# A transformer layer: mixed self-attention, cross attention and a gated FFN

A Trainium2 kernel in Tile, and a series of changes to it. Each change is traced through the code, then its result is given.

The kernel runs one long list of `steps` in Python order. Almost every step issues matmuls on TensorE, and spawned generators then add ScalarE and VectorE work, often a set number of steps later, as `WAIT` states. Weights arrive by DMA, most of them in `raw` tiles, and are split into a high and a low part, mostly in a ring of nine `hl` tiles; a weight product sums high by high, high by low and low by high. Most of the FFN's gate and up products are formed in groups from seven block products, whose accumulators X, Y and Z live in named PSUM banks. PSUM is dealt out as four S banks, three B banks and one C bank, each a tag with one slot, so a bank's next tile waits until every access to the earlier one is done.

## The inputs

The reference program's inputs, by name, type and shape:

~~~text
x: float32 [1, 256, 1024]
mem: float32 [1, 256, 1024]
g_pre_mix: float32 [1, 1024]
w_in: float32 [1, 1024, 3072]
w_out: float32 [1, 1024, 1024]
g_post_mix: float32 [1, 1024]
g_pre_cross: float32 [1, 1024]
g_mem: float32 [1, 1024]
w_cq: float32 [1, 1024, 1024]
w_ckv: float32 [1, 1024, 2048]
w_co: float32 [1, 1024, 1024]
g_post_cross: float32 [1, 1024]
g_pre_ffn: float32 [1, 1024]
w_gate_up: float32 [1, 1024, 5632]
w_down: float32 [1, 2816, 1024]
g_post_ffn: float32 [1, 1024]
~~~

## The kernel

This version passes the check below. Parts that the changes do not touch are left out, as marked.

~~~python
from contextlib import ExitStack
import concourse.bass as bass
import concourse.tile as tile
from concourse import mybir
from concourse._compat import with_exitstack
F32 = mybir.dt.float32
F32R = mybir.dt.float32r
BF16 = mybir.dt.bfloat16
AF = mybir.ActivationFunctionType
ALU = mybir.AluOpType
AX = mybir.AxisListType
P = 128
D = 1024
EPS = 1e-6
MOBA_HEADS = 8
RET_HEADS = 4
CROSS_HEADS = 4
RING = 9
RAW = 6
FFN_Q = 64
HOMES = {0: ('kT', 'qv', None, ''), 1: ('ret', 'qv', None, ''), 2: ('qv', 'kT', 'ret', '21'), 3: ('qv', 'kT', 'ret', '21'), 4: ('kT', 'qv', 'ret', '12')}
SEVEN = tuple(HOMES)
ON_CHIP = (3, 4, 2, 1)
HOME_LOADS = "late-pool"
USE = '0:1 1:1 0:2 1:2 r20 r21 0:5 0:6 0:3 0:7 0:4 1:5 d20 1:6 d0 1:3 d1 1:7 d2 1:4 d21 2:1 d3 2:2 d4 2:5 2:6 2:3 2:7 d5 2:4 3:1 d7 3:2 d9 d6 d8 3:5 3:6 3:3 3:7 d10 3:4 d11 d12 d13 d14 4:1 4:5 4:2 4:6 4:3 4:7 d15 4:4'.split()
SPLIT = '0:1 1:1 0:2 1:2 r20 r21 0:5 0:6 0:3 0:7 0:4 1:5 d20 1:6 d0 1:3 d1 1:7 d2 1:4 d21 2:1 d3 2:2 d4 2:5 2:6 2:3 2:7 d5 2:4 3:1 d7 3:2 d9 d6 d8 3:5 3:6 3:3 3:7 d10 3:4 d11 d12 d13 d14 4:1 4:5 4:2 4:6 4:3 4:7 d15 4:4'.split()
LEAD = 4
DOWN_END = (16, 17, 18, 19)
FIRST_OUT = (0, 512, 768, 1024)
LAST_OUT = (0, 768, 1024)
ROW_TILES = tuple(int(what[1:]) for what in USE if what[0] == "r")
ROWS_AT = FFN_Q
SEVEN_AT = ROWS_AT + 2 * len(ROW_TILES)
DOWN_AT = SEVEN_AT + 8 * len(SEVEN)
WAIT = {
    "cpb0": 2, "cpb1": 1, "cpv0": 7, "cpv1": 1, "cu0": 3, "cu1": 4, "ex_c0": 2, "ex_c1": 1, "ex_m00": 0,
    "ex_m10": 0, "ex_m11": 5, "f0_0": 8, "f0_1": 5, "g_add": 1, "g_silu": 5, "gate0": 3, "gate1": 6,
    "gp1": 5, "gp2": 0, "k_add": 0, "k_hl": 3, "lag": 2, "ret": 9, "low": 6, "mq": 0, "mb": 0, "mrow": 4, "ms": 21, "mst": 5,
    "nm_c0": 6, "nm_c1": 7, "nm_m00": 5, "nm_m10": 5, "nm_m11": 5, "pace": 58, "pv1": 2, "q_hl": 1, "ro0": 7,
    "ro1": 8, "rope_k0": 4, "rope_k1": 10, "rope_q0": 5, "rope_q1": 8, "rope_r0": 4, "rope_r1": 9, "rs": 0,
    "sc_c0": 0, "sc_c1": 0, "u0": 4, "u1": 3, "u2": 2, "u_add": 4, "u_mul": 4, "u_hl": 4, "xa_cross0": 0, "xa_cross1": 1,
    "xa_mix0": 8, "xa_mix1": 4, "near": 18, "now": 5, "sum": 3, "ts": 0, "ts0": 1, "ts1": 1, "s_silu": 4, "s_t0": 4, "s_mul": 1, "s_t1": 1, "xd": 4, "xh_cross0": 1, "xh_cross1": 1, "xh_mix0": 2, "xh_mix1": 2, "xn0": 2, "xn1": 2, "hold0": 1, "hold": 2, "hold_low": 3,
    "xs": 11, "fg0": 4, "fg1": 0, "xw_cross0": 4, "xw_cross1": 3, "xw_mix0": 4, "xw_mix1": 0,
}
WARM = 9
EARLY = 4
C_ID, C_MASK, C_MCOS, C_MSIN, C_RCOS, C_RSIN, C_DEC, C_END = 0, 128, 384, 416, 448, 576, 704, 1728
@with_exitstack
def tile_hybrid_layer(
    ctx: ExitStack,
    tc: tile.TileContext,
# ... lines 52 to 59 left out
):
    nc = tc.nc
    ctx.enter_context(tc.manual_schedule())
    cpool = ctx.enter_context(tc.tile_pool(name="cpool", bufs=1))
    hlp = ctx.enter_context(tc.tile_pool(name="hlp", bufs=RING))
    rawp = ctx.enter_context(tc.tile_pool(name="rawp", bufs=RAW))
    stp = ctx.enter_context(tc.tile_pool(name="stp", bufs=1))
    t2k = ctx.enter_context(tc.tile_pool(name="t2k", bufs=7))
    p4 = ctx.enter_context(tc.tile_pool(name="p4", bufs=2))
    pt4 = ctx.enter_context(tc.tile_pool(name="pt4", bufs=3))
    actp = ctx.enter_context(tc.tile_pool(name="actp", bufs=1))
    sm = ctx.enter_context(tc.tile_pool(name="sm", bufs=12))
    psS = ctx.enter_context(tc.tile_pool(name="psS", bufs=1, space=bass.MemoryType.PSUM))
    psB = ctx.enter_context(tc.tile_pool(name="psB", bufs=1, space=bass.MemoryType.PSUM))
    psC = ctx.enter_context(tc.tile_pool(name="psC", bufs=1, space=bass.MemoryType.PSUM))
    def tok(t):
        return slice(t * P, (t + 1) * P)
    def tmp2k(name):
        return t2k.tile([P, 512], F32, tag="t2k", name=name)
    def small(name):
        return sm.tile([P, 8], F32, tag="sm", name=name)
    turn = [0, 0]
    def accS(name, slot=None):
        if slot is None:
            slot = turn[0]
            turn[0] = (slot + 1) % 4
        return psS.tile([P, 512], F32, tag=f"S{slot}", name=name)
    def accB(name, slot=None):
        if slot is None:
            slot = turn[1]
            turn[1] = (slot + 1) % 3
        return psB.tile([P, 512], F32, tag=f"B{slot}", name=name)
    def home_bank(g, name):
        if g == 0 and name != "Z":
            return accS(f"{name.lower()}{g}", {"X": 2, "Y": 3}[name])
        return accB(f"{name.lower()}{g}", {"X": 0, "Z": 2 if g == 1 else 1, "Y": 2}[name])
    def accC(name):
        return psC.tile([P, 4, P], F32, tag="C", name=name)
    cst = cpool.tile([P, C_DEC], F32, tag="cst", name="cst")
    xg = cpool.tile([P, 288], F32, tag="xg", name="xg")
    gp = xg[:, 0:32].rearrange("p (g k) -> p g k", g=4)
    x_sb = cpool.tile([P, 2, D], F32, tag="x", name="x_sb")
    junk = cpool.tile([P, D], BF16, tag="junk", name="junk")
    mhalf = cpool.tile([P, 8], F32, tag="mhalf", name="mhalf")
    ident = cst[:, C_ID:C_ID + P]
# ... lines 105 to 108 left out
    T = {}
    rstd = {}
    emitted = set()
    def need(*keys):
        missing = [k for k in keys if k not in emitted]
        assert not missing, missing
    def st_tile(name, tag):
        T[f"{name}_k"] = stp.tile([P, 8, 512], F32R, tag=tag, name=name)
        T[name] = T[f"{name}_k"].rearrange("p k (s m) -> p s k m", s=2)
    raws, hls = {}, {}
    items = [("w", q) for q in range(FFN_Q)]
    queue = []
    sums = {}
    def load_home(engine, g, home, part, w):
        if part == 0:
            sums[(g, home)] = actp.tile([P, 2, D], F32, tag=home, name=f"sum_{home}{g}")
        engine.dma_start(sums[(g, home)][:, part, :], weights[w])
    def load_weight():
        if not queue:
            return
        free = ("oT", 7, 1) in emitted
        q = queue.pop(next(n for n, q in enumerate(queue) if free or items[q][0] == "w"))
        kind, w = items[q][:2]
        if kind == "w":
            raws[q] = rawp.tile([P, D], F32, tag="raw", name=f"raw{q}")
            nc.sync.dma_start(raws[q], weights[w])
        else:
            for key in firsts[q]:
                if key[:2] not in follows:
                    load_home(nc.sync, *key)
            load_weight()
# ... lines 140 to 145 left out
    def free_home(q, i):
        if len(ringed) < RING or last_use[ringed[-RING]] + WAIT["lag"] <= i:
            return "hl"
        if q >= FFN_Q and ("oT", 7, 1) in emitted:
            for tag, (a, b) in kept.items():
                if not a - WAIT["ret"] < q <= b and (tag not in homes or last_use[homes[tag]] + WAIT["lag"] <= i):
                    return tag
        return None
    def split_weight(q, parts=1, home="hl"):
        kind = items[q][0]
        if kind == "w":
            raw = raws.pop(q)
        else:
            g, tag, part = items[q][2:5]
            raw = sums[(g, tag)][:, part, :]
        if home == "hl":
            ringed.append(q)
            h = hlp.tile([P, 2, D], F32R, tag="hl", name=f"hl{q}")
        else:
            homes[home] = q
            h = actp.tile([P, 2, D], F32R, tag=home, name=f"hl{q}")
        w = D // parts
        for i in range(parts):
            n = slice(i * w, (i + 1) * w)
            nc.scalar.activation(h[:, 0, n], raw[:, n], AF.Copy)
            nc.vector.tensor_tensor(out=h[:, 1, n], in0=raw[:, n], in1=h[:, 0, n].bitcast(F32), op=ALU.subtract)
        hls[q] = h
        split_at[q] = step_no[0]
        if kind != "w":
            plus, more = items[q][5:7]
            if plus is not None:
                nc.vector.tensor_tensor(out=raw, in0=raw, in1=sums[(g, plus)][:, part, :], op=ALU.add)
# ... lines 178 to 183 left out
    def inv_rms(key, ss0, ss1=None, n=1):
        v = small(f"v_{key}")
        if ss1 is None:
            nc.vector.tensor_scalar(v[:, :n], ss0, EPS, None, op0=ALU.add)
        else:
            nc.vector.tensor_scalar(v[:, :n], ss0, ss1, EPS, op0=ALU.add, op1=ALU.add)
        r = cpool.tile([P, 8], F32, tag=f"r_{key}", name=f"r_{key}")
        nc.gpsimd.tensor_tensor(out=r[:, :n], in0=v[:, :n], in1=mhalf[:, :n], op=ALU.pow)
        rstd[key] = r
        return r
    def mean_square(dst, src, n):
        nc.scalar.activation(junk[:, :n], src, AF.Square, scale=1.0 / 32.0, accum_out=dst)
    def gain_split(name, g, src, k):
        dst, cols = T[name], slice(0, 256)
        emitted.update(((name, k, 0), (name, k, 1)))
        nc.scalar.activation(dst[:, 0, k, cols], src, AF.Copy, scale=gp[:, g, k:k + 1])
        nc.vector.scalar_tensor_tensor(dst[:, 1, k, cols], src, gp[:, g, k:k + 1], dst[:, 0, k, cols].bitcast(F32),
                                       op0=ALU.mult, op1=ALU.subtract)
    def split4(name, k0, t, c, n=4):
        dst = T[name][:, 0] if name == "fT" else T[name]
        nc.scalar.activation(dst[:, 0, k0:k0 + n, tok(t)], c[:, :n, :], AF.Copy)
        nc.vector.tensor_tensor(out=dst[:, 1, k0:k0 + n, tok(t)], in0=c[:, :n, :],
                                in1=dst[:, 0, k0:k0 + n, tok(t)].bitcast(F32), op=ALU.subtract)
        emitted.update((name, k, t) for k in range(k0, k0 + n))
    def evac(dst, acc, r):
        nc.scalar.activation(dst, acc, AF.Copy, scale=r)
    def row_rms(key):
        T[f"R_{key}"] = cpool.tile([P, 256], F32, tag="R", name=f"R_{key}")
        c = accC(f"c_R_{key}")
        for t in range(2):
            nc.tensor.transpose(c[:, t, :], rstd[f"{key}{t}"][:, 0:1].to_broadcast([P, P]), ident)
        nc.scalar.activation(T[f"R_{key}"], c[:, 0:2, :].rearrange("p t k -> p (t k)"), AF.Copy)
    active = []
    step_no = [0]
    resumed = [0]
    def spawn(gen, wait=0):
        active.append([step_no[0] + wait, gen])
    def run_side():
        for item in list(active):
            while item[0] <= step_no[0]:
                resumed[0] += 1
                try:
                    item[0] = step_no[0] + next(item[1])
                except StopIteration:
                    active.remove(item)
                    break
# ... lines 230 to 249 left out
    def softmax_unit(key, n, keys, scale, fill, row=None, finish=None, after=None):
# ... lines 251 to 257 left out
        p = p4.tile([P, D], F32, tag="p4", name=f"p_{key}")
# ... lines 259 to 278 left out
        if finish is None:
            pt = pt4.tile([P, 8, P], F32, tag="pt4", name=f"ptT_{key}")
# ... lines 281 to 292 left out
    def masked_banks(t, g):
        keys = P * (t + 1)
        mask = cst[:, C_MASK + 256 - keys:C_MASK + 256]
        T[f"s_m{t}{g}"] = [accS(f"s_m{t}{g}{e}", e) for e in range(2)]
        wide = mask[:, None, :].to_broadcast([P, 512 // keys, keys])
        one, two = [s.rearrange("p (h k) -> p h k", k=keys) for s in T[f"s_m{t}{g}"]]
        nc.scalar.activation(one, wide, AF.Copy)
        nc.vector.tensor_copy(two, wide)
        yield 0
# ... lines 302 to 319 left out
    def moba_units():
        yield from moba_unit(0, 0, masked_banks(1, 0))
        yield WAIT["u1"]
        yield from moba_unit(1, 0, masked_banks(1, 1))
        yield WAIT["u2"]
        yield from moba_unit(1, 1)
# ... lines 326 to 362 left out
    def ret_scores():
        need("rqk0", "rqk1")
        for kb in range(2):
# ... lines 366 to 368 left out
            for j in range(2):
                for e in range(2):
                    rows = slice(64 * e, 64 * e + 64)
                    nc.tensor.matmul(s[e][:, j * n:(j + 1) * n], T["rkT"][rows, j, tok(kb)],
                                     T["rqT"][rows, j, kb * P:256], start=True, stop=True)
            for e in range(2):
                if kb == 0 or e == 0:
                    buf = tmp2k(f"ra{kb}{e}")
                a = buf[:, kb * e * 256:kb * e * 256 + 2 * n].rearrange("p (j i) -> p j i", j=2)
                T[f"ra{kb}{e}"] = a
# ... lines 379 to 382 left out
    def ret_out(t):
        need("rv0", f"rv{t}")
        o = accS(f"ro{t}")
        v = T["rv"]
# ... lines 387 to 394 left out
        for h in range(4):
            nc.scalar.activation(junk[:, :P], o[:, h * P:(h + 1) * P], AF.Square, scale=float(P) ** -0.5,
                                 accum_out=ss[:, h:h + 1])
        inv_rms(f"ro{t}", ss[:, 0:4], n=4)
        on = tmp2k(f"on{t}")
        T[f"ron{t}"] = on
        nc.vector.tensor_tensor(out=on.rearrange("p (h d) -> p h d", h=4),
# ... lines 402 to 404 left out
    def ret_gate(t, acc):
        sg = tmp2k(f"rsg{t}")
        nc.scalar.activation(sg, acc, AF.Silu, scale=rstd[f"x{t}"][:, 0:1])
        on = T[f"ron{t}"]
        nc.vector.tensor_tensor(out=on, in0=on, in1=sg, op=ALU.mult)
        yield WAIT[f"gate{t}"]
        c = accC(f"c_ro{t}")
        for j in range(4):
            nc.tensor.transpose(c[:, j, :], on[:, j * P:(j + 1) * P], ident)
        split4("mixT", 4, t, c)
    posts = {}
    def load_gpost(i, wait=0):
        if wait:
            yield wait
        g = cpool.tile([P, D], F32, tag="gpost", name=f"gpost{i}")
        nc.sync.dma_start(g, gpost[i:i + 1, :].to_broadcast([P, D]))
        T["gpost"] = g
        yield 0
    def post_half(stage, t, half, acc):
        key = f"{stage}{t}"
        if key not in posts:
            posts[key] = (small(f"ss_{key}"), [None, None])
        ss, cg = posts[key]
        mean_square(ss[:, half:half + 1], acc, 512)
        cg[half] = tmp2k(f"cg_{key}{half}")
        nc.vector.tensor_tensor(out=cg[half], in0=acc, in1=T["gpost"][:, half * 512:(half + 1) * 512], op=ALU.mult)
    def post_add(stage, t):
        ss, cg = posts.pop(f"{stage}{t}")
        r = inv_rms(f"p_{stage}{t}", ss[:, 0:1], ss[:, 1:2])
        for half in range(2):
            xs = x_sb[:, t, half * 512:(half + 1) * 512]
            nc.vector.scalar_tensor_tensor(xs, cg[half], r[:, 0:1], xs, op0=ALU.mult, op1=ALU.add)
    def post_and_pre(stage, t, g, dst_name, key):
        post_add(stage, t)
        yield WAIT[f"xa_{stage}{t}"]
        ss = small(f"ssx_{stage}{t}")
        mean_square(ss[:, 0:1], x_sb[:, t, :], D)
        inv_rms(f"{key}{t}", ss[:, 0:1])
        yield WAIT[f"xw_{stage}{t}"]
        dst = T[dst_name]
        src = x_sb[:, t, :]
        if stage == "cross":
            src = p4.tile([P, D], F32, tag="p4", name=f"xn{t}")
            nc.scalar.activation(src, x_sb[:, t, :], AF.Copy, scale=rstd[f"{key}{t}"][:, 0:1])
            yield WAIT[f"xn{t}"]
        for half in range(2):
            a = accS(f"xt_{stage}{t}{half}")
            for j in range(4):
                k = half * 4 + j
                nc.tensor.transpose(a[:, j * P:(j + 1) * P], src[:, k * P:(k + 1) * P], ident)
            for j in range(4):
                k = half * 4 + j
                nc.scalar.activation(dst[:, 0, k, tok(t)], a[:, j * P:(j + 1) * P], AF.Copy, scale=gp[:, g, k:k + 1])
            for j in range(4):
                k = half * 4 + j
                nc.vector.scalar_tensor_tensor(dst[:, 1, k, tok(t)], a[:, j * P:(j + 1) * P], gp[:, g, k:k + 1],
                                               dst[:, 0, k, tok(t)].bitcast(F32), op0=ALU.mult, op1=ALU.subtract)
                emitted.add((dst_name, k, t))
            if half == 0:
                yield WAIT[f"xh_{stage}{t}"]
        if stage == "cross" and t == 1 and SEVEN:
            spawn(token_sums(), WAIT["ts"])
    def tri(dst, a, b, start, stop):
        nc.tensor.matmul(dst, a[0], b[0], start=start, stop=False, skip_group_check=True)
        nc.tensor.matmul(dst, a[0], b[1], start=False, stop=False, skip_group_check=True)
        nc.tensor.matmul(dst, a[1], b[0], start=False, stop=stop, skip_group_check=True)
    def hi_lo(hi, lo, src):
        nc.scalar.activation(hi, src, AF.Copy)
        nc.vector.tensor_tensor(out=lo, in0=src, in1=hi.bitcast(F32), op=ALU.subtract)
    def half_tiles(name):
        return [pt4.tile([P, 4, 256], F32R, tag="pt4", name=f"{name}{i}") for i in range(2)]
    def cross_unit(t):
        def fill(s):
            qh, ql, kh, kl = T["cqh"], T["cql"], T["ckh"], T["ckl"]
            for h in range(4):
                for kk in range(2):
                    k = 2 * h + kk
                    tri(s[h // 2][:, (h % 2) * 256:(h % 2 + 1) * 256],
                        (qh[:, k, tok(t)], ql[k // 4][:, k % 4, tok(t)]), (kh[:, k, :], kl[:, k, :]), kk == 0, kk == 1)
                if h == 1:
                    yield WAIT[f"sc_c{t}"]
            emitted.add(f"cs{t}")
        def finish(b, src):
            if "pth" not in T:
                need("cs0", "cs1")
                T["pth"] = actp.tile([P, 8, 256], F32R, tag="ret", name="pth")
                T["ptl"] = half_tiles("ptl")
            hi_lo(T["pth"][:, 4 * b:4 * b + 4, tok(t)], T["ptl"][b][:, :, tok(t)], src)
            emitted.add(f"pc{t}{b}")
        return softmax_unit(f"c{t}", 4, 256, 0.0625, fill, rstd[f"x1{t}"], finish)
    def cross_pv(hp):
        need(f"pc0{hp}", f"pc1{hp}")
        for pair in range(2):
            a = accS(f"co{hp}{pair}").rearrange("p (j q) -> p j q", j=2)
            k0 = 4 * hp + 2 * pair
            h = k0 // 2
            for i in range(2):
                n = slice((k0 + i) * P, (k0 + i + 1) * P)
                for mb in range(2):
                    tri(a[:, i, :], (T["cvh"][:, mb, n], T["cvl"][:, mb, n]),
                        (T["pth"][:, 2 * h + mb, :], T["ptl"][hp][:, 2 * pair + mb, :]), mb == 0, mb == 1)
            hi_lo(T["oT"][:, 0, k0:k0 + 2, :], T["oT"][:, 1, k0:k0 + 2, :], a)
            emitted.update(("oT", k0 + i, t) for i in range(2) for t in range(2))
            if pair == 0:
                yield WAIT[f"cpb{hp}"]
    def ffn_gate_T(i, acc):
        buf = tmp2k(f"sg{i}")
        T[f"sg{i}"] = buf
        sg = buf[:, 0:256]
        nc.scalar.activation(sg, acc[:, 256:512], AF.Copy)
        yield WAIT["g_add"]
        nc.vector.tensor_tensor(out=sg, in0=acc[:, 0:256], in1=sg, op=ALU.add)
        yield WAIT["g_silu"]
        nc.scalar.activation(sg, sg, AF.Silu)
        emitted.add(f"sg{i}")
    def ffn_up_T(i, acc):
        buf = T.pop(f"sg{i}")
        f = buf[:, 256:512]
        nc.scalar.activation(f, acc[:, 256:512], AF.Copy)
        yield WAIT["u_add"]
        nc.vector.tensor_tensor(out=f, in0=acc[:, 0:256], in1=f, op=ALU.add)
        yield WAIT["u_mul"]
        need(f"sg{i}")
        nc.vector.tensor_tensor(out=f, in0=f, in1=buf[:, 0:256], op=ALU.mult)
        yield WAIT["u_hl"]
        if i == 20:
            T["f5"] = p4.tile([P, 2, 2, 256], F32R, tag="p4", name="f5")
        dst = T["f5"] if i >= 20 else T["fT"][:, (i // 4) % 2]
        hi_lo(dst[:, 0, i % 4, :], dst[:, 1, i % 4, :], f)
        emitted.update(("fT", i, t) for t in range(2))
        if i < 20:
            emitted.difference_update(("fT", i - 8, t) for t in range(2))
    def token_sums():
        T["comb"] = [(pt4 if i < 3 else p4).tile([P, 2, 4, P], F32R, tag="pt4" if i < 3 else "p4", name=f"comb{i}")
                     for i in range(4)]
        for i in range(4):
            need(*[("x2T", 2 * i + e, t) for e in range(2) for t in range(2)])
            x = tmp2k(f"xs{i}")
            pair = x.rearrange("p (e m) -> p e m", e=2)
            ks = slice(2 * i, 2 * i + 2)
            nc.vector.tensor_tensor(out=pair, in0=T["x2T"][:, 0, ks, :].bitcast(F32), in1=T["x2T"][:, 1, ks, :].bitcast(F32),
                                    op=ALU.add)
            c = tmp2k(f"cs{i}")
            nc.vector.tensor_tensor(out=c[:, 0:256].rearrange("p (e m) -> p e m", e=2),
                                    in0=x[:, 0:256].rearrange("p (e m) -> p e m", e=2), in1=pair[:, :, P:256],
                                    op=ALU.subtract)
            nc.vector.tensor_tensor(out=c[:, 256:384], in0=c[:, 128:256], in1=x[:, 0:P], op=ALU.subtract)
            nc.vector.tensor_tensor(out=c[:, 384:512], in0=c[:, 256:384], in1=x[:, 256:384], op=ALU.add)
            yield WAIT["ts0"]
            hi_lo(T["comb"][i][:, 0].rearrange("p c m -> p (c m)"), T["comb"][i][:, 1].rearrange("p c m -> p (c m)"), c)
            emitted.add(f"comb{i}")
            yield WAIT["ts1"]
    def token_operand(m, i):
        plain_k = {1: (2 * i, 0), 2: (2 * i + 1, 0), 4: (2 * i + 1, 1)}
        if m in plain_k:
            k, t = plain_k[m]
            return T["x2T"][:, 0, k, tok(t)], T["x2T"][:, 1, k, tok(t)]
        need(f"comb{i}")
        c = {7: 0, 5: 1, 6: 2, 3: 3}[m]
        return T["comb"][i][:, 0, c, :], T["comb"][i][:, 1, c, :]
    def f_store(g, t, f):
        c = accC(f"c_f{g}_{t}")
        for i in range(4):
            nc.tensor.transpose(c[:, i, :], f[:, i * P:(i + 1) * P], ident)
        dst = T["fT"][:, g % 2]
        nc.scalar.activation(dst[:, 0, :, tok(t)], c, AF.Copy)
        nc.vector.tensor_tensor(out=dst[:, 1, :, tok(t)], in0=c, in1=dst[:, 0, :, tok(t)].bitcast(F32), op=ALU.subtract)
        emitted.update(("fT", 4 * g + i, t) for i in range(4))
        emitted.difference_update(("fT", 4 * g - 8 + i, t) for i in range(4))
    parts = {}
    def seven_done(g, m, acc):
        if m == 1:
            accs[(g, "Z")] = home_bank(g, "Z")
            nc.scalar.activation(accs[(g, "Z")], acc, AF.Copy)
        elif m in (5, 6):
            parts[(g, m)] = tmp2k(f"s{m}_{g}")
            nc.scalar.activation(parts[(g, m)], acc, AF.Copy)
        elif m == 2:
            parts[(g, 1)] = tmp2k(f"s1_{g}")
            nc.scalar.activation(parts[(g, 1)], acc, AF.Silu)
            emitted.add(("silu", g))
        elif m == 3:
            need(("silu", g))
            f = parts[(g, 6)]
            nc.vector.tensor_tensor(out=f, in0=acc, in1=f, op=ALU.subtract)
            nc.vector.tensor_tensor(out=f, in0=f, in1=parts[(g, 1)], op=ALU.mult)
            yield WAIT["s_t0"]
            f_store(g, 0, f)
        elif m == 7:
# ... lines 594 to 602 left out
    def final(t, n):
        nc.sync.dma_start(out[tok(t), n], x_sb[:, t, n])
# ... lines 605 to 627 left out
    def out_done(c, t, acc):
        post_half("mix", t, c, acc)
        if c == 1:
            spawn(post_and_pre("mix", t, 1, "x1T", "x1"))
            if t == 1:
                spawn(load_gpost(1, WAIT["gp1"]))
    def k_done(i, acc):
        kf = tmp2k(f"kf{i}")[:, 0:256]
        nc.scalar.activation(kf, acc[:, 256:512], AF.Copy)
        yield WAIT["k_add"]
        nc.vector.tensor_tensor(out=kf, in0=acc[:, 0:256], in1=kf, op=ALU.add)
        nc.vector.tensor_tensor(out=kf, in0=kf, in1=T["R_mem"], op=ALU.mult)
        yield WAIT["k_hl"]
        hi_lo(T["ckh"][:, i, :], T["ckl"][:, i, :], kf)
    def cq_done(i, acc):
        qf = tmp2k(f"qf{i}")[:, 0:256]
        nc.scalar.activation(qf, acc[:, 256:512], AF.Copy)
        yield WAIT["k_add"]
        nc.vector.tensor_tensor(out=qf, in0=acc[:, 0:256], in1=qf, op=ALU.add)
        yield WAIT["k_hl"] if i < 7 else WAIT["q_hl"]
        hi_lo(T["cqh"][:, i, :], T["cql"][i // 4][:, i % 4, :], qf)
        emitted.add(f"cq{i}")
        if i == 7:
            need(*[f"cq{k}" for k in range(8)])
            for t in range(2):
                spawn(cross_unit(t), WAIT[f"cu{t}"])
    def v_done(c, t, acc):
        if "cvh" not in T:
            need("cs0", "cs1")
            T["cvh"] = actp.tile([P, 2, D], F32R, tag="kT", name="cvh")
            T["cvl"] = actp.tile([P, 2, D], F32R, tag="qv", name="cvl")
        n = slice(c * 512, (c + 1) * 512)
        r = rstd[f"mem{t}"][:, 0:1]
        evac(T["cvh"][:, t, n], acc, r)
        nc.vector.scalar_tensor_tensor(T["cvl"][:, t, n], acc, r, T["cvh"][:, t, n].bitcast(F32), op0=ALU.mult,
                                       op1=ALU.subtract)
        if t == 1:
            spawn(cross_pv(c), WAIT[f"cpv{c}"])
    def co_done(c, t, acc):
        post_half("cross", t, c, acc)
        if c == 1:
            spawn(post_and_pre("cross", t, 3, "x2T", "x2"))
            if t == 1:
                spawn(load_gpost(2, WAIT["gp2"]))
# ... lines 672 to 686 left out
    def last_done(a, b, src):
        if not ends:
            T["cg"] = p4.tile([P, D], F32, tag="p4", name="cg_ffn1")
# ... lines 690 to 720 left out
    def row_steps(tiles, done, st):
        for i in tiles:
            for half in range(2):
                steps.append(("row", nq[0], half, st, i, done))
            nq[0] += 1
    def plain(chunks):
        return [(c, kp) for c in chunks for kp in range(4)]
# ... lines 728 to 730 left out
    def mark(name):
        starts[name] = len(steps)
# ... lines 733 to 754 left out
    def gu_done(i, acc):
        return ffn_up_T(i - 100, acc) if i >= 100 else ffn_gate_T(i, acc)
    def add(q_item):
        items.append(q_item)
        return len(items) - 1
# ... lines 760 to 781 left out
    def seven_step(g, m, part, q):
        acc = {1: "X", 6: "X", 7: "X", 4: "X", 2: "Z", 5: "Y", 3: "Y"}[m]
        begin = part == 0 and m in (1, 5)
        steps.append(("seven", q, g, m, part, acc, begin))
# ... lines 786 to 813 left out
    NQ = len(items)
# ... lines 815 to 849 left out
    raws[0] = rawp.tile([P, D], F32, tag="raw", name="raw0")
    nc.scalar.dma_start(raws[0][:, 0:512], weights[0, :, 0:512])
    xr = [p4.tile([P, 4, 256], F32, tag="p4", name=f"xr{i}") for i in range(2)]
# ... lines 853 to 855 left out
    def one(n):
        return nc.const_aps.tensor(1.0, [P, n], BF16)
    for _ in range(WARM):
        nc.tensor.matmul(warm, one(P), one(512), start=True, stop=True)
    qv = actp.tile([P, 2048], F32, tag="qv", name="qv")
    T["qT"] = qv[:, 0:1024].rearrange("p (j m) -> p j m", j=4)
    T["mv"] = qv[:, 1024:2048].rearrange("p (t d) -> p t d", t=2)
    kr = actp.tile([P, 2048], F32, tag="kT", name="kr")
# ... lines 864 to 866 left out
    rvd = actp.tile([P, 2048], F32, tag="ret", name="rvd")
# ... lines 868 to 871 left out
    raws[1] = rawp.tile([P, D], F32, tag="raw", name="raw1")
# ... lines 873 to 882 left out
    load_weight()
    def x_split(*ks):
        for k in ks:
            gain_split("xT", 0, xr[k // 4][:, k % 4, :], k)
    def mem_stats():
        mn = []
        for t in range(2):
            m = pt4.tile([P, D], F32, tag="pt4", name=f"memn{t}")
# ... lines 891 to 901 left out
    def x_load():
        for t in range(2):
            nc.sync.dma_start(x_sb[:, t, :], x[tok(t), :])
        nc.sync.dma_start(cst[:, :C_DEC], consts[:, :C_DEC])
        yield 0
    def x_stats():
        for t in range(2):
            ss = small(f"ss_x{t}")
            mean_square(ss[:, 0:1], x_sb[:, t, :], D)
            inv_rms(f"x{t}", ss[:, 0:1])
        yield 0
    def mem_split():
        mr = [p4.tile([P, 4, 256], F32, tag="p4", name=f"mr{i}") for i in range(2)]
        for i in range(2):
            nc.sync.dma_start(mr[i], memT[:, 4 * i:4 * i + 4, :])
        yield 4
        st_tile("memT", "stA")
        for k in range(8):
            gain_split("memT", 2, mr[k // 4][:, k % 4, :], k)
            yield 1
    raw = raws.pop(0)
    hls[0] = hlp.tile([P, 2, D], F32R, tag="hl", name="hl0")
# ... lines 924 to 938 left out
    pending_split = list(range(2, NQ))
    accs, downs = {}, {}
    for i, s in enumerate(steps):
        step_no[0] = i
        if i == starts["out"] - 2:
            spawn(mem_split(), 0)
        if i == starts["k"]:
            st_tile("x1T", "stB")
            T["ckh"] = actp.tile([P, 8, 256], F32R, tag="kT", name="ckh")
            T["ckl"] = actp.tile([P, 8, 256], F32R, tag="qv", name="ckl")
        if i == starts["cq"]:
            T["cqh"] = actp.tile([P, 8, 256], F32R, tag="ret", name="cqh")
            T["cql"] = half_tiles("cql")
        if i == starts["v"]:
            st_tile("oT", "stB")
        if i == starts["co"]:
            st_tile("x2T", "stA")
        if i == starts["ffn"]:
            f = stp.tile([P, 2, 2, 4, 256], F32R, tag="stB", name="fT")
            T["fT"] = f
        if s[0] == "first":
            _, q, c = s
            need(("xT", q, 0))
            h = hls[q][:, :, c * 512:(c + 1) * 512]
            for a, (hx, hw) in enumerate(((0, 0), (1, 0), (0, 1))):
                for t in range(2):
                    begin = q == 0 and a == 0
                    if begin:
                        accs[(c, t)] = accS(f"acc{c}{t}")
                    nc.tensor.matmul(accs[(c, t)], T["xT"][:, hx, q, tok(t)], h[:, hw, :], start=begin, stop=False)
        elif s[0] == "col":
            _, q, t, st, kp, key, first, last, done = s
            if first:
                accs[key] = accC(f"acc{i}").rearrange("p j k -> p (j k)") if st == "memT" and key == (1, 0) else accB(f"acc{i}")
            acc = accs[key]
            h = hls[q].rearrange("p s (k n) -> p s k n", k=2)
            for kk in range(2):
                k = 2 * kp + kk
                need((st, k, t))
                xh = T[st][:, 0, k, tok(t)]
                xl = T[st][:, 1, k, tok(t)]
                nc.tensor.matmul(acc, xh, h[:, 0, kk, :], start=(first and kk == 0), stop=False)
                nc.tensor.matmul(acc, xh, h[:, 1, kk, :], start=False, stop=False)
                nc.tensor.matmul(acc, xl, h[:, 0, kk, :], start=False, stop=(last and kk == 1))
            if last:
                del accs[key]
                done(key[0], t, acc)
        elif s[0] == "row":
            _, q, half, st, nt, done = s
            if half == 0:
                accs["row"] = accB(f"acc{i}", 1 + q % 2)
            acc = accs["row"]
            if half == 0:
                need(*[(st, k, t) for k in range(8) for t in range(2)])
            wide, narrow = (range(6), ()) if half == 0 else (range(6, 8), range(8))
            if q % 2:
                wide, narrow = (range(2), range(8)) if half == 0 else (range(2, 8), ())
            ops = [(k, 1) for k in wide] + [(k, 0) for k in narrow]
            if q % 2 and half == 0:
                ops = ops[2:] + ops[:2]
            for k, w in ops:
                begin = half == 0 and (k, w) == ops[0]
                end = half == 1 and (k, w) == ops[-1]
                if w:
                    nc.tensor.matmul(acc, hls[q][:, 0, k * P:(k + 1) * P], T[f"{st}_k"][:, k, :], start=begin, stop=end,
# ... lines 1004 to 1007 left out
            if half == 1:
                spawn(done(nt, acc))
        elif s[0] == "down":
            _, q, t, j, kk, halves = s[:6]
            c0, c1 = s[6] if len(s) > 6 else (0, 512)
            for half in halves:
# ... lines 1014 to 1018 left out
                last = 4 * j + kk == DOWN_END[-1]
                need(("fT", 4 * j + kk, t))
                f = T["f5"] if j == 5 else T["fT"][:, j % 2]
                fh, fl = f[:, 0, kk, tok(t)], f[:, 1, kk, tok(t)]
# ... lines 1023 to 1026 left out
                nc.tensor.matmul(bank, fh, wl, start=False, stop=False, skip_group_check=True)
                nc.tensor.matmul(bank, fl, wh, start=False, stop=last, skip_group_check=True)
                if last and t:
                    last_done(half * 512 + c0, half * 512 + c1, bank)
                elif last:
                    down_done(half, acc)
        elif s[0] == "seven":
            _, q, g, m, part, name, begin = s
            if begin:
                accs[(g, name)] = home_bank(g, name)
            acc = accs[(g, name)]
            h = hls[q].rearrange("p s (k n) -> p s k n", k=2)
            for kk in range(2):
                xh, xl = token_operand(m, 2 * part + kk)
                end = part == 1 and kk == 1
                for n, (a, w) in enumerate(((xh, 0), (xh, 1), (xl, 0))):
                    nc.tensor.matmul(acc, a, h[:, w, kk, :], start=begin and kk == 0 and n == 0, stop=end and n == 2,
                                     skip_group_check=True)
            if part == 1:
                spawn(seven_done(g, m, accs[(g, name)]))
        if i in opening:
            opening[i]()
        if i in late:
            spawn(late[i]())
        run_side()
        quiet = resumed[0] == 0
        resumed[0] = 0
        if pending_split:
            q = pending_split[0]
            paced = q <= 2 + WAIT["pace"] * 0.01 * i
            home = free_home(q, i)
            hold = 0 <= i - starts["ffn"] + WAIT["hold0"] < WAIT["hold"] and q - s[1] > WAIT["hold_low"]
            if q >= FFN_Q:
                paced = q not in after or split_at[after[q]] + WAIT["sum"] <= i
                near = due[q] - i <= (WAIT["near"] if i - split_at[q - 1] >= 2 else WAIT["now"])
            else:
                near = q - s[1] <= WAIT["low"]
            if paced and home and not hold and (quiet or near):
                split_weight(pending_split.pop(0), 2 if q < 4 else 1, home)
    step_no[0] += 1000
    run_side()
    assert not active and not pending_split
def _layout(inputs):
    import numpy as np
    a = {k: np.asarray(v) for k, v in inputs.items()}
    def cols(w, c0, order, n=512):
        return [w[kp * 256:(kp + 1) * 256, c0:c0 + n].reshape(2, P, n).transpose(1, 0, 2).reshape(P, 2 * n)
                for kp in order]
    k4 = range(4)
    blocks = []
    w_in, w_out = a["w_in"][0], a["w_out"][0]
    blocks += [w_in[k * P:(k + 1) * P, 0:D] for k in k4]
    for kp in (2, 3):
        for c in (0, 1):
            blocks += cols(w_in, c * 512, (kp,))
    for c in (3, 4, 5, 2):
        blocks += cols(w_in, c * 512, k4)
    for c in range(2):
        blocks += cols(w_out, c * 512, (2, 3, 0, 1))
    def rows(w, i):
        return [w[:, i * P:(i + 1) * P].reshape(8, P, P).transpose(1, 0, 2).reshape(P, D)]
    w_cq, w_ckv, w_co = a["w_cq"][0], a["w_ckv"][0], a["w_co"][0]
    for w in (w_ckv, w_cq):
        for i in range(8):
            blocks += rows(w, i)
    for c in (2, 3):
        blocks += cols(w_ckv, c * 512, k4)
    for half in range(2):
        for c in range(2):
            blocks += cols(w_co, c * 512, (2 * half, 2 * half + 1))
    gu, dn = a["w_gate_up"][0], a["w_down"][0]
    ff = dn.shape[0]
    def gate_up(tiles):
        return [b for i in tiles for b in rows(gu, i) + rows(gu, ff // P + i)]
    def quarter(k_half, c0):
        ks = [2 * i + k_half for i in range(4)]
        return [np.concatenate([gu[k * P:(k + 1) * P, c0:c0 + 512] for k in ks[2 * b:2 * b + 2]], axis=1) for b in range(2)]
    def seven(j):
        return [b for k_half in range(2) for c0 in (512 * j, ff + 512 * j) for b in quarter(k_half, c0)]
    blocks += gate_up(ROW_TILES)
    for j in SEVEN:
        blocks += seven(j)
    blocks += [dn[k * P:(k + 1) * P] for k in range(ff // P)]
    weights = np.stack(blocks)
    def tiles_T(v):
        return np.ascontiguousarray(v[0].T.reshape(8, P, 256).transpose(1, 0, 2))
    gpre = np.stack([a["g_pre_mix"][0], a["g_pre_cross"][0], a["g_mem"][0], a["g_pre_ffn"][0]])
    gpre = np.ascontiguousarray(gpre.reshape(4, 8, P).transpose(2, 0, 1))
    gpost = np.stack([a["g_post_mix"][0], a["g_post_cross"][0], a["g_post_ffn"][0]])
# ... lines 1116 to 1123 left out
    for inv, oc, os_ in ((m_inv, C_MCOS, C_MSIN), (r_inv, C_RCOS, C_RSIN)):
# ... lines 1125 to 1127 left out
        for t in range(2):
            rows = slice(t * P, (t + 1) * P)
            c[:, oc + t * d:oc + (t + 1) * d] = np.concatenate([co[rows], co[rows]], axis=1)
            c[:, os_ + t * d:os_ + (t + 1) * d] = np.concatenate([-si[rows], si[rows]], axis=1)
# ... lines 1132 to 1145 left out
def kernel(**inputs):
# ... lines 1147 to 1152 left out
    for name, v in _layout(inputs).items():
        arrays[f"in_{name}_dram"] = v
        args.append(nc.dram_tensor(f"in_{name}_dram", v.shape, _mybir.dt.from_np(v.dtype), kind="ExternalInput").ap())
    args.append(nc.dram_tensor("out_0_dram", (256, D), _mybir.dt.float32, kind="ExternalOutput").ap())
# ... lines 1157 to 1161 left out
~~~

## The check

Each version is built for the chip and then run in the instruction-level simulator with its race detector on. The run must end, and the outputs must be finite and agree with the reference within bounds. A version can fail by a data race (a PSUM bank conflict among them), a semaphore race, a deadlock, NaN or inf, wrong values, a read of memory that it has not written, or a refusal by the build. The simulator fills memory that was never written with NaN and refuses most reads of bytes that still belong to an earlier tile. Tile gives a tile its slot at its first write; tiles of one tag take their slots in the order in which the code first writes them, while other ready work may be reordered; a deadlock over slots is found when the kernel is built.

## Change 1, to the kernel above

~~~diff
--- before.py
+++ after.py
@@ -92,7 +92,7 @@
     def home_bank(g, name):
         if g == 0 and name != "Z":
             return accS(f"{name.lower()}{g}", {"X": 2, "Y": 3}[name])
-        return accB(f"{name.lower()}{g}", {"X": 0, "Z": 2 if g == 1 else 1, "Y": 2}[name])
+        return accB(f"{name.lower()}{g}", {"X": 0, "Z": 1, "Y": 2}[name])
     def accC(name):
         return psC.tile([P, 4, P], F32, tag="C", name=name)
     cst = cpool.tile([P, C_DEC], F32, tag="cst", name="cst")
@@ -126,8 +126,7 @@
     def load_weight():
         if not queue:
             return
-        free = ("oT", 7, 1) in emitted
-        q = queue.pop(next(n for n, q in enumerate(queue) if free or items[q][0] == "w"))
+        q = queue.pop(0)
         kind, w = items[q][:2]
         if kind == "w":
             raws[q] = rawp.tile([P, D], F32, tag="raw", name=f"raw{q}")
@@ -986,7 +985,7 @@
         elif s[0] == "row":
             _, q, half, st, nt, done = s
             if half == 0:
-                accs["row"] = accB(f"acc{i}", 1 + q % 2)
+                accs["row"] = accB(f"acc{i}")
             acc = accs["row"]
             if half == 0:
                 need(*[(st, k, t) for k in range(8) for t in range(2)])
~~~

The change puts Z of every group in B1, lets load_weight pop the queue's head without testing ("oT", 7, 1), and gives row accumulators the next bank in accB's rotation. Two things are to be checked: whether each B bank's earlier tile is released without needing work queued behind its next tile's first write, and whether home loads create their sums tiles only after cvh, cvl and pth.

USE begins `0:1 1:1 0:2 1:2`. The m == 1 branch of seven_done writes Z by a Copy on nc.scalar, and the Silu that last reads z0 is issued only after 0:2. With both Z tiles in B1, z1's Copy waits for z0, whose Silu stands behind that Copy. The PSUM page of the Trainium skill calls ScalarE's queue strict FIFO, so this is a circle, in the ffn steps.

`load_home` creates its tile in actp under `tag=home`, one slot; HOMES gives group 0 `'kT'`, which v_done needs for cvh. The removed test skipped home entries until ("oT", 7, 1), which cross_pv emits after v_done. `queue.pop(0)` takes a home entry once it heads the queue, with loads running ahead of use, so sum_kT0 fills kT before cvh.

evac then waits on nc.scalar for kT. sum_kT0 needs its split, also on nc.scalar: a home item is 64 or later, item 64 reuses weight 55's `hl` slot, and v_done first runs at weight 51, so that split is queued behind evac. Splits stop, raw slots stay full, and the v steps precede the Z fault.

Verdict: it deadlocks.

Result: the version deadlocked.

~~~text
DeadlockException: Deadlock detected!
Tile cvh_1791 (needed by I-1793, InstActivation from kernel.py::208) is waiting for a slot of tag 'kT' of pool 'actp' (bufs=1); all of that tag's slots are held by sum_kT0_1681.
Tile raw63_1814 (needed by I-1815, InstDMACopy from kernel.py::133) is waiting for a slot of tag 'raw' of pool 'rawp' (bufs=6); all of that tag's slots are held by raw57_1601, raw58_1632, raw59_1658, raw60_1670, raw61_1683, raw62_1799.
If the tiles on a line above must be live at the same time, raise bufs= for their tag or give some of them another tag.
  line 1156, in kernel: with _tile.TileContext(nc) as tc:
~~~

## Change 2, to the kernel above

~~~diff
--- before.py
+++ after.py
@@ -986,7 +986,7 @@
         elif s[0] == "row":
             _, q, half, st, nt, done = s
             if half == 0:
-                accs["row"] = accB(f"acc{i}", 1 + q % 2)
+                accs["row"] = accB(f"acc{i}", 1 + q % 2 if q >= FFN_Q else None)
             acc = accs["row"]
             if half == 0:
                 need(*[(st, k, t) for k in range(8) for t in range(2)])
~~~

The change lets the row steps with q below FFN_Q take their accumulator from accB's rotation over three banks, while later row steps keep 1 + q % 2. Two things are to be checked: whether k_done and cq_done have read each rotated bank before its next accumulator starts, and whether the shifted turn[1] gives the later accB tiles of the v and co steps banks that can be released in time.

_layout gives the k and cq steps eight row blocks each, weights 32 to 47, so sixteen accumulators now rotate over B0, B1 and B2. A row's second half calls `spawn(done(nt, acc))`, and run_side resumes it in that same step. k_done and cq_done issue the Copy of `acc[:, 256:512]`, yield WAIT["k_add"], which is 0, and go straight on to the add that reads `acc[:, 0:256]`. Both reads of a bank are therefore issued before the next row's first matmul, and the matmuls that they read are already issued. When the bank returns three rows later, its earlier readers are already queued.

Sixteen extra calls move turn[1] by 16 mod 3 = 1. That renames the banks of later rotated tiles but keeps the order of the steps and the rule that a bank returns at the third call. v_done issues evac and the subtraction in an accumulator's last step, and co_done issues post_half's two reads likewise. The first fixed banks of the ffn steps thus follow tiles whose readers are already queued, and none of these waits points at later work.

Verdict: it passes the check.

Result: the version passed the check.

## Change 3, to the kernel above

This one passes the check and is taken as given; a later change starts from it.

~~~diff
--- before.py
+++ after.py
@@ -22,8 +22,8 @@
 SEVEN = tuple(HOMES)
 ON_CHIP = (3, 4, 2, 1)
 HOME_LOADS = "late-pool"
-USE = '0:1 1:1 0:2 1:2 r20 r21 0:5 0:6 0:3 0:7 0:4 1:5 d20 1:6 d0 1:3 d1 1:7 d2 1:4 d21 2:1 d3 2:2 d4 2:5 2:6 2:3 2:7 d5 2:4 3:1 d7 3:2 d9 d6 d8 3:5 3:6 3:3 3:7 d10 3:4 d11 d12 d13 d14 4:1 4:5 4:2 4:6 4:3 4:7 d15 4:4'.split()
-SPLIT = '0:1 1:1 0:2 1:2 r20 r21 0:5 0:6 0:3 0:7 0:4 1:5 d20 1:6 d0 1:3 d1 1:7 d2 1:4 d21 2:1 d3 2:2 d4 2:5 2:6 2:3 2:7 d5 2:4 3:1 d7 3:2 d9 d6 d8 3:5 3:6 3:3 3:7 d10 3:4 d11 d12 d13 d14 4:1 4:5 4:2 4:6 4:3 4:7 d15 4:4'.split()
+USE = '0:1 1:1 0:2 1:2 r20 r21 0:5 0:6 0:3 0:7 0:4 d20 1:5 d0 1:6 d1 1:3 d2 d3 1:7 d21 1:4 2:1 d4 2:2 2:5 2:6 2:3 2:7 d5 2:4 3:1 d7 3:2 d9 d6 d8 3:5 3:6 3:3 3:7 d10 3:4 d11 d12 d13 d14 4:1 4:5 4:2 4:6 4:3 4:7 d15 4:4'.split()
+SPLIT = '0:1 1:1 0:2 1:2 r20 0:5 r21 0:6 0:3 0:7 0:4 d20 1:5 d0 1:6 d1 1:3 d2 d3 1:7 d21 1:4 2:1 2:2 d4 2:5 2:6 2:3 2:7 d5 2:4 3:2 3:1 d7 d6 d9 d8 3:5 3:3 3:6 3:7 3:4 d10 d12 d11 d14 d13 4:1 4:2 4:5 4:6 4:3 d15 4:7 4:4'.split()
 LEAD = 4
 DOWN_END = (16, 17, 18, 19)
 FIRST_OUT = (0, 512, 768, 1024)
~~~

## Change 4, on top of change 2

~~~diff
--- before.py
+++ after.py
@@ -986,7 +986,7 @@
         elif s[0] == "row":
             _, q, half, st, nt, done = s
             if half == 0:
-                accs["row"] = accB(f"acc{i}", 1 + q % 2 if q >= FFN_Q else None)
+                accs["row"] = accB(f"acc{i}")
             acc = accs["row"]
             if half == 0:
                 need(*[(st, k, t) for k in range(8) for t in range(2)])
~~~

The change makes every row step, including those of r20 and r21, take its accumulator from accB's rotation instead of fixing B1 or B2 for q at or above FFN_Q. Two things are to be checked: whether the rotation keeps the r20 and r21 accumulators off B0 while accs[(1, "X")] is open, and whether ffn_gate_T and ffn_up_T release their banks before Y of group 1 needs B2.

Step 1:1 opens `accs[(1, "X")]` through home_bank, which is accB slot 0. X also takes m = 6, 7 and 4, so x1 holds B0 until 1:4, far behind r20 and r21 in USE. Each row tile has a gate and an up block, so r20 and r21 make four accB calls. home_bank passes a slot and leaves turn[1] alone, so the four calls take consecutive slots of three, and one of the first three is B0 whatever turn[1] holds.

That row's first matmul waits for B0. B0 is freed only after the matmuls of 1:6, 1:7 and 1:4, which stand behind the row on TensorE. The TensorE page of the Trainium skill says that matmuls start and complete in program order, so they cannot pass it. The row waits for x1, and x1 waits for matmuls behind the row.

The other place holds: ffn_gate_T finishes reading one step after its row, ffn_up_T four steps after, and five products of two steps each separate r21 from 1:5, which opens Y in B2. The circle at B0 stops the build first.

Verdict: it deadlocks.

Result: the version deadlocked.

~~~text
DeadlockException: Deadlock detected!
Tile acc139_2339 (needed by I-2340, InstMatmult from kernel.py::1006) is waiting for a slot of tag 'B0' of pool 'psB' (bufs=1); all of that tag's slots are held by x1_2198.
Tile raw106_2599 (needed by I-2600, InstDMACopy from kernel.py::134) is waiting for a slot of tag 'raw' of pool 'rawp' (bufs=6); all of that tag's slots are held by raw100_2337, raw103_2553, raw88_2226, raw91_2237, raw94_2263, raw97_2305.
If the tiles on a line above must be live at the same time, raise bufs= for their tag or give some of them another tag.
  line 1157, in kernel: with _tile.TileContext(nc) as tc:
~~~

## Change 5, on top of change 3

This one passes the check and is taken as given; some later changes start from it.

~~~diff
--- before.py
+++ after.py
@@ -39,7 +39,7 @@
     "nm_c0": 6, "nm_c1": 7, "nm_m00": 5, "nm_m10": 5, "nm_m11": 5, "pace": 58, "pv1": 2, "q_hl": 1, "ro0": 7,
     "ro1": 8, "rope_k0": 4, "rope_k1": 10, "rope_q0": 5, "rope_q1": 8, "rope_r0": 4, "rope_r1": 9, "rs": 0,
     "sc_c0": 0, "sc_c1": 0, "u0": 4, "u1": 3, "u2": 2, "u_add": 4, "u_mul": 4, "u_hl": 4, "xa_cross0": 0, "xa_cross1": 1,
-    "xa_mix0": 8, "xa_mix1": 4, "near": 18, "now": 5, "sum": 3, "ts": 0, "ts0": 1, "ts1": 1, "s_silu": 4, "s_t0": 4, "s_mul": 1, "s_t1": 1, "xd": 4, "xh_cross0": 1, "xh_cross1": 1, "xh_mix0": 2, "xh_mix1": 2, "xn0": 2, "xn1": 2, "hold0": 1, "hold": 2, "hold_low": 3,
+    "xa_mix0": 8, "xa_mix1": 4, "near": 18, "now": 5, "sum": 3, "ts": 1, "xk0": 2, "xk1": 1, "ts0": 1, "ts1": 1, "s_silu": 4, "s_t0": 4, "s_mul": 1, "s_t1": 1, "xd": 4, "xh_cross0": 1, "xh_cross1": 1, "xh_mix0": 2, "xh_mix1": 2, "xn0": 2, "xn1": 2, "hold0": 1, "hold": 2, "hold_low": 3,
     "xs": 11, "fg0": 4, "fg1": 0, "xw_cross0": 4, "xw_cross1": 3, "xw_mix0": 4, "xw_mix1": 0,
 }
 WARM = 9
@@ -413,6 +413,7 @@
             nc.tensor.transpose(c[:, j, :], on[:, j * P:(j + 1) * P], ident)
         split4("mixT", 4, t, c)
     posts = {}
+    sums_x = {}
     def load_gpost(i, wait=0):
         if wait:
             yield wait
@@ -460,10 +461,21 @@
                 nc.vector.scalar_tensor_tensor(dst[:, 1, k, tok(t)], a[:, j * P:(j + 1) * P], gp[:, g, k:k + 1],
                                                dst[:, 0, k, tok(t)].bitcast(F32), op0=ALU.mult, op1=ALU.subtract)
                 emitted.add((dst_name, k, t))
+            if stage == "cross":
+                spawn(keep_tokens(t, half, g, a), WAIT[f"xk{t}"])
             if half == 0:
                 yield WAIT[f"xh_{stage}{t}"]
         if stage == "cross" and t == 1 and SEVEN:
             spawn(token_sums(), WAIT["ts"])
+    def keep_tokens(t, half, g, a):
+        for j in range(4):
+            k = half * 4 + j
+            if k % 2 == 0 and t == 0:
+                sums_x[k // 2] = tmp2k(f"xs{k // 2}")
+            nc.scalar.activation(sums_x[k // 2][:, (k % 2) * 256 + t * P:(k % 2) * 256 + t * P + P],
+                                 a[:, j * P:(j + 1) * P], AF.Copy, scale=gp[:, g, k:k + 1])
+        emitted.add(("xs", half, t))
+        yield 0
     def tri(dst, a, b, start, stop):
         nc.tensor.matmul(dst, a[0], b[0], start=start, stop=False, skip_group_check=True)
         nc.tensor.matmul(dst, a[0], b[1], start=False, stop=False, skip_group_check=True)
@@ -538,12 +550,9 @@
         T["comb"] = [(pt4 if i < 3 else p4).tile([P, 2, 4, P], F32R, tag="pt4" if i < 3 else "p4", name=f"comb{i}")
                      for i in range(4)]
         for i in range(4):
-            need(*[("x2T", 2 * i + e, t) for e in range(2) for t in range(2)])
-            x = tmp2k(f"xs{i}")
+            need(("xs", i // 2, 0), ("xs", i // 2, 1))
+            x = sums_x[i]
             pair = x.rearrange("p (e m) -> p e m", e=2)
-            ks = slice(2 * i, 2 * i + 2)
-            nc.vector.tensor_tensor(out=pair, in0=T["x2T"][:, 0, ks, :].bitcast(F32), in1=T["x2T"][:, 1, ks, :].bitcast(F32),
-                                    op=ALU.add)
             c = tmp2k(f"cs{i}")
             nc.vector.tensor_tensor(out=c[:, 0:256].rearrange("p (e m) -> p e m", e=2),
                                     in0=x[:, 0:256].rearrange("p (e m) -> p e m", e=2), in1=pair[:, :, P:256],
@@ -986,7 +995,7 @@
         elif s[0] == "row":
             _, q, half, st, nt, done = s
             if half == 0:
-                accs["row"] = accB(f"acc{i}", 1 + q % 2)
+                accs["row"] = accB(f"acc{i}", 1 + q % 2 if q >= FFN_Q else None)
             acc = accs["row"]
             if half == 0:
                 need(*[(st, k, t) for k in range(8) for t in range(2)])
~~~

## Change 6, on top of change 5

~~~diff
--- before.py
+++ after.py
@@ -995,7 +995,7 @@
         elif s[0] == "row":
             _, q, half, st, nt, done = s
             if half == 0:
-                accs["row"] = accB(f"acc{i}", 1 + q % 2 if q >= FFN_Q else None)
+                accs["row"] = accB(f"acc{i}", 1 + q % 2)
             acc = accs["row"]
             if half == 0:
                 need(*[(st, k, t) for k in range(8) for t in range(2)])
~~~

The change returns the row steps with q below FFN_Q to the fixed banks 1 + q % 2, so every row accumulator again alternates between B1 and B2. Two things are to be checked: whether k_done and cq_done finish reading a bank before the row step two later writes it, and whether the turn[1] that the row steps no longer advance gives later accB tiles banks that are released in time.

The rows with q below FFN_Q are weights 32 to 47, so `1 + q % 2` puts even ones in B1 and odd ones in B2. A row is two steps, and a bank returns two rows later. The second half spawns k_done or cq_done, which run_side resumes in the same step. The Copy reads one half of acc, the yield of WAIT["k_add"] is 0, and the add reads the other half at once. Later operations do not read acc. Every read is thus issued before even the next row starts, and none needs later matmuls.

Sixteen calls leave the rotation, which sets turn[1] back by one modulo three for what follows. A rotated bank still returns at the third accB call. The col accumulators of the out, v and co steps are read in their own last step: out_done and co_done call post_half, whose Square and multiply read acc immediately, and v_done issues evac and its subtraction. Whichever bank a later tile receives, the earlier tile's readers are already queued ahead of its first matmul, so every wait can end.

Verdict: it passes the check.

Result: the version passed the check.

## Change 7, to the kernel above

~~~diff
--- before.py
+++ after.py
@@ -1033,7 +1033,7 @@
         elif s[0] == "seven":
             _, q, g, m, part, name, begin = s
             if begin:
-                accs[(g, name)] = home_bank(g, name)
+                accs[(g, name)] = accB(f"{name.lower()}{g}")
             acc = accs[(g, name)]
             h = hls[q].rearrange("p s (k n) -> p s k n", k=2)
             for kk in range(2):
@@ -1056,7 +1056,7 @@
             paced = q <= 2 + WAIT["pace"] * 0.01 * i
             home = free_home(q, i)
             hold = 0 <= i - starts["ffn"] + WAIT["hold0"] < WAIT["hold"] and q - s[1] > WAIT["hold_low"]
-            if q >= FFN_Q:
+            if q >= FFN_Q + 8:
                 paced = q not in after or split_at[after[q]] + WAIT["sum"] <= i
                 near = due[q] - i <= (WAIT["near"] if i - split_at[q - 1] >= 2 else WAIT["now"])
             else:
@@ -1103,7 +1103,7 @@
         return [np.concatenate([gu[k * P:(k + 1) * P, c0:c0 + 512] for k in ks[2 * b:2 * b + 2]], axis=1) for b in range(2)]
     def seven(j):
         return [b for k_half in range(2) for c0 in (512 * j, ff + 512 * j) for b in quarter(k_half, c0)]
-    blocks += gate_up(ROW_TILES)
+    blocks += cols(gu, 0, k4) + cols(gu, ff, k4) + gate_up(ROW_TILES)
     for j in SEVEN:
         blocks += seven(j)
     blocks += [dn[k * P:(k + 1) * P] for k in range(ff // P)]
~~~

The change takes each opening X or Y accumulator from accB's rotation, adds eight column blocks before gate_up(ROW_TILES) in weights, and moves the split-pacing threshold to FFN_Q + 8. Two things are to be checked: whether ROWS_AT, SEVEN_AT and DOWN_AT still index the blocks that _layout puts there, and whether the rotation never picks a B bank whose open accumulator needs later matmuls.

ROWS_AT is 64, SEVEN_AT is 64 + 2·2 = 68 and DOWN_AT is 68 + 8·5 = 108. _layout now puts eight column blocks at 64 to 71, so the row blocks start at 72, the seven blocks at 76 and the down blocks at 116. The three constants are eight short, which would give wrong values. A deadlock over slots is found earlier, when the kernel is built.

Step 0:1 now takes x0 from the rotation, while seven_done still puts z0 in B1. If x0 receives B1, the Copy that first writes z0 reads x0. It waits for a release that counts its own read, and also 0:6, 0:7 and 0:4 later on.

The other slots close too. If x0 receives B0, x1 takes B1, and its first matmul waits for z0, whose 0:2 matmuls stand behind it on TensorE. If x0 receives B2, z1's Copy waits there for x0, whose 0:6 Copy is queued behind it on ScalarE. No value of turn[1] lets the build finish.

Verdict: it deadlocks.

Result: the version deadlocked.

~~~text
DeadlockException: Deadlock detected!
Tile z0_2191 (needed by I-2192, InstActivation from kernel.py::578) is waiting for a slot of tag 'B1' of pool 'psB' (bufs=1); all of that tag's slots are held by x0_2172.
Tile raw75_2208 (needed by I-2209, InstDMACopy from kernel.py::134) is waiting for a slot of tag 'raw' of pool 'rawp' (bufs=6); all of that tag's slots are held by raw69_1833, raw70_1893, raw71_1929, raw72_1999, raw73_2152, raw74_2196.
If the tiles on a line above must be live at the same time, raise bufs= for their tag or give some of them another tag.
  line 1157, in kernel: with _tile.TileContext(nc) as tc:
~~~

## Change 8, on top of change 5

~~~diff
--- before.py
+++ after.py
@@ -22,8 +22,8 @@
 SEVEN = tuple(HOMES)
 ON_CHIP = (3, 4, 2, 1)
 HOME_LOADS = "late-pool"
-USE = '0:1 1:1 0:2 1:2 r20 r21 0:5 0:6 0:3 0:7 0:4 d20 1:5 d0 1:6 d1 1:3 d2 d3 1:7 d21 1:4 2:1 d4 2:2 2:5 2:6 2:3 2:7 d5 2:4 3:1 d7 3:2 d9 d6 d8 3:5 3:6 3:3 3:7 d10 3:4 d11 d12 d13 d14 4:1 4:5 4:2 4:6 4:3 4:7 d15 4:4'.split()
-SPLIT = '0:1 1:1 0:2 1:2 r20 0:5 r21 0:6 0:3 0:7 0:4 d20 1:5 d0 1:6 d1 1:3 d2 d3 1:7 d21 1:4 2:1 2:2 d4 2:5 2:6 2:3 2:7 d5 2:4 3:2 3:1 d7 d6 d9 d8 3:5 3:3 3:6 3:7 3:4 d10 d12 d11 d14 d13 4:1 4:2 4:5 4:6 4:3 d15 4:7 4:4'.split()
+USE = '0:1 1:1 0:2 1:2 r20 r21 0:5 0:6 0:3 0:7 0:4 1:5 d20 1:6 d0 1:3 d1 1:7 d2 1:4 d21 2:1 d3 2:2 d4 2:5 2:6 2:3 2:7 d5 2:4 3:1 d7 3:2 d9 d6 d8 3:5 3:6 3:3 3:7 d10 3:4 d11 d12 d13 d14 4:1 4:5 4:2 4:6 4:3 4:7 d15 4:4'.split()
+SPLIT = '0:1 1:1 0:2 1:2 r20 r21 0:5 0:6 0:3 0:7 0:4 1:5 d20 1:6 d0 1:3 d1 1:7 d2 1:4 d21 2:1 d3 2:2 d4 2:5 2:6 2:3 2:7 d5 2:4 3:1 d7 3:2 d9 d6 d8 3:5 3:6 3:3 3:7 d10 3:4 d11 d12 d13 d14 4:1 4:5 4:2 4:6 4:3 4:7 d15 4:4'.split()
 LEAD = 4
 DOWN_END = (16, 17, 18, 19)
 FIRST_OUT = (0, 512, 768, 1024)
~~~

The change replaces the USE and SPLIT strings with two identical ones, which move down blocks among the products and make split order equal use order. Two things are to be checked: whether every ("fT", i, t) is emitted before its down step under the new spacing, and whether xs, cs, sg and parts tiles can still get their t2k slots in the order in which they are first written.

USE is now the kernel's own string, and keep_tokens adds nothing to `steps`, so each `need` on fT falls at the kernel's offsets under the same s_ waits of 4, 4, 1 and 1. In numbers, ffn_up_T emits tile 20 after 4 + 4 + 4 = 12 steps, while r21, five products of group 0 and 1:5 put 4 + 10 + 2 = 16 steps before d20. f_store of group 2 removes tiles 0 to 3 only after 2:3, and d3 precedes 2:2.

token_sums runs four rounds two steps apart. Round i last reads xs{i}, and hi_lo reads cs{i} one step later. Round 0 has xs0 to xs3 and cs0, plus s1_0 and s1_1 from 0:2 and 1:2: seven tiles.

r20 needs all of x2T, so sg20 is written only after round 0's reads of xs0. Round 1 then has xs1 to xs3, cs1, s1_0, s1_1 and sg20, again seven. sg21 follows four steps after sg20, when xs2 is spent, and s5_0 comes after the last hi_lo. Every slot is released by work already queued.

Verdict: it passes the check.

Result: the version passed the check.

## Change 9, to the kernel above

~~~diff
--- before.py
+++ after.py
@@ -92,7 +92,7 @@
     def home_bank(g, name):
         if g == 0 and name != "Z":
             return accS(f"{name.lower()}{g}", {"X": 2, "Y": 3}[name])
-        return accB(f"{name.lower()}{g}", {"X": 0, "Z": 2 if g == 1 else 1, "Y": 2}[name])
+        return accB(f"{name.lower()}{g}", {"X": 0, "Z": 1, "Y": 2}[name])
     def accC(name):
         return psC.tile([P, 4, P], F32, tag="C", name=name)
     cst = cpool.tile([P, C_DEC], F32, tag="cst", name="cst")
~~~

The change places the Z accumulator of group 1 in bank B1, the bank that Z of every other group uses, instead of B2. Two things are to be checked: whether the Copy that first writes Z of group 1 can run without waiting on work for Z of group 0 queued behind it, and whether the r20 and r21 accumulators in B1 start only after Z of group 1 is read.

USE opens with `0:1 1:1 0:2 1:2`. When a product with m == 1 ends, seven_done issues `nc.scalar.activation(accs[(g, "Z")], acc, AF.Copy)` in that product's last step, with no yield before it. So z0 is first written after 0:1 and z1 after 1:1, both now in B1, a tag with one slot. At z1's Copy, z0 is still open: the matmuls of 0:2 accumulate into it, and the m == 2 branch reads it by a Silu on nc.scalar.

That Silu is issued after 0:2, so it stands behind the Copy into z1. The Copy waits for B1, B1 is released only once the Silu has read z0, and the PSUM page of the Trainium skill states that ScalarE's queue is strict FIFO. Two open tiles share one slot, and the circle closes on ScalarE alone.

r20 and r21 follow 1:2, so an accumulator of theirs in B1 is first written after both Silus in the code. That order is right, but those steps lie behind the stopped Copy.

Verdict: it deadlocks.

Result: the version deadlocked.

~~~text
DeadlockException: Deadlock detected!
Tile z1_2218 (needed by I-2219, InstActivation from kernel.py::578) is waiting for a slot of tag 'B1' of pool 'psB' (bufs=1); all of that tag's slots are held by z0_2191.
Tile raw91_2237 (needed by I-2238, InstDMACopy from kernel.py::134) is waiting for a slot of tag 'raw' of pool 'rawp' (bufs=6); all of that tag's slots are held by raw71_1929, raw72_1999, raw73_2152, raw74_2196, raw75_2208, raw88_2226.
If the tiles on a line above must be live at the same time, raise bufs= for their tag or give some of them another tag.
  line 1157, in kernel: with _tile.TileContext(nc) as tc:
~~~
